# A change to a kernel

A Trainium2 kernel in Tile. Each change is traced through the code before it is run; then its result is given, and at the end why.

## The inputs

From the reference program:

~~~python
D_MODEL = 1024
BATCH = 1
SEQ = 512
DEPTH = 2
FOX_HEADS = 8
FOX_HEAD_DIM = 64
DIFF_HEADS = 4
DIFF_HEAD_DIM = 64
DIFF_V_DIM = 2 * DIFF_HEAD_DIM
FOX_WIDTH = FOX_HEADS * FOX_HEAD_DIM
DIFF_WIDTH = DIFF_HEADS * DIFF_V_DIM
MIX_WIDTH = FOX_WIDTH + DIFF_WIDTH
D_FF = 2816
Q_BLOCK = 128
ROPE_THETA = 10000.0
NORM_EPS = 1e-5
FFN_RES_WEIGHT = 0.5
IN_SPLITS = [FOX_WIDTH, FOX_WIDTH, FOX_WIDTH, FOX_HEADS,
             2 * DIFF_HEADS * DIFF_HEAD_DIM, 2 * DIFF_HEADS * DIFF_HEAD_DIM, DIFF_WIDTH]
IN_COLS = int(sum(IN_SPLITS))
IN_OFFSETS = [int(v) for v in np.cumsum(IN_SPLITS)[:-1]]
kernel_name = "hymba_fox_diffattn_macaron"
_drawn_inputs = setup_inputs
def setup_inputs(seed: int = 0) -> dict:
    key = jax.random.key(seed)
    ks = jax.random.split(key, 20)
    nrm = lambda k, shape, fan_in: jax.random.normal(k, shape, jnp.float32) * fan_in ** -0.5
    gain = lambda k, shape: 1.0 + 0.02 * jax.random.normal(k, shape, jnp.float32)
    return {
        "x": jax.random.normal(ks[0], (BATCH, SEQ, D_MODEL), jnp.float32),
        "ffn1_norm": gain(ks[1], (DEPTH, D_MODEL)),
        "ffn1_w_gate_up": nrm(ks[2], (DEPTH, D_MODEL, 2 * D_FF), D_MODEL),
        "ffn1_w_down": nrm(ks[3], (DEPTH, D_FF, D_MODEL), D_FF),
        "mix_norm": gain(ks[4], (DEPTH, D_MODEL)),
        "w_in": nrm(ks[5], (DEPTH, D_MODEL, IN_COLS), D_MODEL),
        "forget_bias": jax.random.uniform(ks[6], (DEPTH, FOX_HEADS), jnp.float32, 1.0, 4.0),
        "lambda_q1": 0.1 * jax.random.normal(ks[7], (DEPTH, DIFF_HEAD_DIM), jnp.float32),
        "lambda_k1": 0.1 * jax.random.normal(ks[8], (DEPTH, DIFF_HEAD_DIM), jnp.float32),
        "lambda_q2": 0.1 * jax.random.normal(ks[9], (DEPTH, DIFF_HEAD_DIM), jnp.float32),
        "lambda_k2": 0.1 * jax.random.normal(ks[10], (DEPTH, DIFF_HEAD_DIM), jnp.float32),
        "diff_subln": gain(ks[11], (DEPTH, DIFF_V_DIM)),
        "w_out": nrm(ks[12], (DEPTH, MIX_WIDTH, D_MODEL), MIX_WIDTH),
        "ffn2_norm": gain(ks[13], (DEPTH, D_MODEL)),
        "ffn2_w_gate_up": nrm(ks[14], (DEPTH, D_MODEL, 2 * D_FF), D_MODEL),
        "ffn2_w_down": nrm(ks[15], (DEPTH, D_FF, D_MODEL), D_FF),
        "final_norm": gain(ks[16], (D_MODEL,)),
    }
def setup_inputs(seed=0):
    import zlib
    import numpy as np
    out = dict(_drawn_inputs(seed))
    spreads = {}
    factors = {'ffn1_norm': 4.097,
     'lambda_q2': 4.713,
     'diff_subln': 16.326,
     'ffn2_norm': 5.817,
     'final_norm': 8.139,
     'mix_norm': 2.762}
    for name, (base, spread) in spreads.items():
        noise = np.random.default_rng([zlib.crc32(name.encode()), seed]).standard_normal(out[name].shape)
        drawn = base * np.exp(spread * noise) if base else spread * noise
        out[name] = __import__('jax').numpy.asarray(drawn.astype(out[name].dtype))
    for name, factor in factors.items():
        out[name] = (out[name] * factor).astype(out[name].dtype)
    return out
~~~

## The kernel

This version passes the check below. Parts that the changes do not touch are left out, as marked.

~~~python
import math
from contextlib import ExitStack
import concourse.bass as bass
import concourse.tile as tile
from concourse import mybir
from concourse._compat import with_exitstack
F32 = mybir.dt.float32
F32R = mybir.dt.float32r
BF16 = mybir.dt.bfloat16
AF = mybir.ActivationFunctionType
ALU = mybir.AluOpType
AX = mybir.AxisListType
P = 128
S = 512
D = 1024
KT = D // P
KP = KT // 2
FF = 2816
DEPTH = 2
FOX_H = 8
DIFF_H = 4
NB = S // P
EPS = 1e-5
WARM = 10
V_BANKS = "aaab"
LAG = 1
LEAD = 70
TARGET = [128, 228, 280, 334, 380, 466, 478, 512, 520, 552, 564, 594, 612]
PARTS_OF = [(256, 512, 512, 512, 512, 512)] + [(512, 512, 256, 512, 512, 512)] * (2 * DEPTH - 1)
BLOCKS = ("11", "12", "21", "22")
B11, B21, B22, T1, T2, T3, T4 = range(7)
XFORM = {"1": B11, "2": B21, "3": B22, "4": T4, "5": T1, "6": T2, "7": T3}
STEADY = "1562734"
FIRST = "1256374"
def rf(t):
    return t.bitcast(F32)
@with_exitstack
def trunk(ctx, tc, xT, x, gains, gain_row, w_gu, w_dn, w_in, w_ff, w_out, fbias, lams, subln, consts, rope, out):
    nc = tc.nc
    act, dve, pool, pe, sp = nc.scalar, nc.vector, nc.gpsimd, nc.tensor, nc.sync
    const = ctx.enter_context(tc.tile_pool(name="const", bufs=1))
    sb = ctx.enter_context(tc.tile_pool(name="sb", bufs=1))
    sm = ctx.enter_context(tc.tile_pool(name="sm", bufs=4))
    ps = ctx.enter_context(tc.tile_pool(name="ps", bufs=1, space=bass.MemoryType.PSUM))
    dram = ctx.enter_context(tc.tile_pool(name="dram", bufs=2, space=bass.MemoryType.DRAM))
    turn = {}
    def nxt(key, n):
        i = turn.get(key, 0)
        turn[key] = i + 1
        return i % n
    def psum(tag, name=None):
        return ps.tile([P, S], F32, tag=tag, name=name or f"ps_{tag}", bufs=3 if tag == "a" else 5)
    def home(tag, shape, dt, name):
        return sb.tile(shape, dt, tag=tag, name=name, bufs=1)
    def t_tile(shape, dt, name, i=None):
        return home(f"t{nxt('t', 6) if i is None else i}", shape, dt, name)
    step = [1024]
    def split(src, hi, lo):
        act.copy(out=hi, in_=src)
        dve.tensor_tensor(out=lo, in0=src, in1=rf(hi), op=ALU.subtract)
        return hi, lo
    def split_w(src, hi, lo):
        w = min(step[0], src.shape[-1])
        for o in range(0, src.shape[-1], w):
            split(src[:, o:o + w], hi[:, o:o + w], lo[:, o:o + w])
        return hi, lo
    def ring_tile(tag, cols):
        g = home(tag, [P, 2, 1024], F32R, "wg")
        return g[:, 0, :cols], g[:, 1, :cols]
    def raw_tile(tag, cols, src):
        t = home(tag, [P, 1024], F32, "raw")
        w = min(step[0], cols)
        for o in range(0, cols, w):
            sp.dma_start(out=t[:, o:o + w], in_=src[:, o:o + w])
        return t[:, :cols]
    RING = ("G4", "G3", "G2", "G0", "G1")
    MIX = ("G1", "G2", "G0")
    stream = []
    busy = set()
    def forms(order, groups, cols, where, ring0):
# ... lines 81 to 86 left out
        def get(b, h, must=True):
# ... lines 88 to 94 left out
            if b in "57":
                one, two = {"5": ("21", "22"), "7": ("11", "21")}[b]
                t = raw_tile(tag, cols, where(one, h)[1])
                pool.dma_start(out=t, in_=where(two, h)[1], accum_op=ALU.add)
            else:
                t = raw_tile(tag, cols, where(b, h)[1])
# ... lines 101 to 123 left out
    def gu_units(n, c, order, i):
        groups = PARTS_OF[n][c] // 256
        base = sum(8 if w == 512 else 4 for w in PARTS_OF[n][:c])
        tags = {("11", 0): "R0", ("11", 1): "R1", ("7", 0): "R2", ("22", 0): "V0", ("7", 1): "V1",
                ("22", 1): "V2", ("12", 0): "V3", ("12", 1): "V4", ("5", 0): "s0", ("5", 1): "s1"}
        if groups == 1:
            tags = {(b, 0): tags[b, 1] for b in ("11", "7", "22", "12", "5")}
        return forms(order, groups, 1024, lambda b, h: (
            tags.get((b, h)), w_gu[n, base + BLOCKS.index(b) * groups + h] if b in BLOCKS else None), i)
    def dn_units(n, c, order, i):
        cols = PARTS_OF[n][c] // 256 * 512
        base = sum(PARTS_OF[n][:c]) // 256 * 4 * 512
        tags = {"11": "s2", "7": "R2", "22": "V0", "12": "V3", "5": "s0"}
        def where(b, h):
            src = None
            if b in BLOCKS:
                o = base + BLOCKS.index(b) * cols
                src = w_dn[n, o * P:(o + cols) * P].rearrange("(p s) -> p s", p=P)
            return tags.get(b), src
        return forms(order, 1, cols, where, i)
    def plain(src, raw_tag, tag):
        got = []
        def need():
            if not got and raw_tag not in busy:
                busy.add(raw_tag)
                got.append(raw_tile(raw_tag, 1024, src))
        def make():
            need()
            busy.discard(raw_tag)
            if tag is None:
                w = xt_[len_x.pop(0)]
                return split(got[0], w[:, 0:1024], w[:, 1024:2048])
            return split(got[0], *ring_tile(tag, 1024))
        return tag, 3, need, make
    NCH = len(PARTS_OF[0])
    PARTS = [("u", 0)]
# ... lines 160 to 162 left out
    def part_order(kind, c):
        return FIRST if (kind, c) == ("u", 0) else STEADY
    xt_ = [None] * KP
    len_x = list(range(KP)) * DEPTH
    OUT_K = (4, 5, 6, 7, 0, 1, 2)
# ... lines 168 to 181 left out
    now = [None]
    def ensure(n):
        while len(ready) < n and pos[0] < len(stream):
            tag, _, _, make = stream[pos[0]]
            if tag in live:
                return
            pos[0] += 1
            if tag is not None:
                live.add(tag)
            ready.append((tag, make()))
            for i, (_, early, need, _) in enumerate(stream[pos[0]:pos[0] + 9]):
                if i < early and running:
                    need()
    def next_w(ahead=4, keep=False):
        live.discard(now[0])
        ensure(1 + ahead)
        tag, w = ready.pop(0)
        now[0] = None if keep else tag
        return w
    gains_sb = const.tile([P, 7, KT], F32, name="gains_sb")
    ngains = const.tile([P, 7, KT], F32, name="ngains")
    warm_in = const.tile([P, 5], BF16, name="warm_in")
    pool.memset(warm_in, 0.0)
    zero = const.tile([P, 1], F32, name="zero")
    pool.memset(zero, 0.0)
    act.dma_start(out=gains_sb, in_=gains)
    act.activation(out=zero, in_=zero, func=AF.Silu)
    warm_ps = psum("b")
    for i in range(WARM):
        pe.matmul(warm_ps[0:1, :], warm_in[:, 0:1], warm_in[:, 0:1].broadcast_to([P, S]), start=True, stop=True)
    ident = const.tile([P, P], F32, name="ident")
    identb = const.tile([P, P], BF16, name="identb")
    maskw = const.tile([P, S], BF16, name="maskw")
    maskb = maskw[:, S - P:S]
    ones = const.tile([P, P], F32R, name="ones")
    eps_t = const.tile([P, 1], F32, name="eps_t")
    subln_sb = const.tile([P, DEPTH], F32, name="subln_sb")
    fb_sb = const.tile([P, DEPTH, NB, FOX_H], F32, name="fb_sb")
    pt3 = [const.tile([P, 256], F32R, name=f"pt3_{j}") for j in range(2)]
    xs = [const.tile([P, D], F32, name=f"x{t}") for t in range(NB)]
    def first_consts():
        sp.dma_start(out=ident, in_=consts[:, 0:P])
        stage = home("s2", [P, 1024], F32, "stage")
        sp.dma_start(out=stage[:, 0:3 * P], in_=consts[:, P:4 * P])
        pool.tensor_copy(out=ones, in_=stage[:, 2 * P:3 * P])
        pool.tensor_copy(out=identb, in_=ident)
        pool.memset(maskw[:, 0:S - P], 0.0)
        pool.tensor_copy(out=maskb, in_=stage[:, 0:P])
        pool.memset(eps_t, EPS)
        sp.dma_start(out=subln_sb, in_=subln)
        sp.dma_start(out=fb_sb, in_=fbias.partition_broadcast(P))
        for j in range(2):
            pool.memset(rf(pt3[j][:, 0:P]), 0.0)
    def refine(y, v, t):
        dve.tensor_tensor(out=t, in0=v, in1=y, op=ALU.mult)
        dve.tensor_tensor(out=t, in0=t, in1=y, op=ALU.mult)
        dve.tensor_scalar(out=t, in0=t, scalar1=-0.5, scalar2=1.5, op0=ALU.mult, op1=ALU.add)
        dve.tensor_tensor(out=y, in0=y, in1=t, op=ALU.mult)
    norm = {}
    def squares(half):
        if "ss" not in norm:
            norm["ss"] = sm.tile([P, NB], F32, tag="ss", name="ss", bufs=2)
        for t in (2 * half, 2 * half + 1):
            sq = home("s2", [P, 1024], F32, "sq")
            act.activation(out=sq, in_=xs[t], func=AF.Square, accum_out=norm["ss"][:, t:t + 1])
    def half_squares(ts, c):
        if "s2" not in norm:
            norm["s2"] = sm.tile([P, 2, NB], F32, tag="ss", name="ss2", bufs=2)
        for t in ts:
            sq = home("s2", [P, S], F32, "sq")
            act.activation(out=sq, in_=xs[t][:, c * S:(c + 1) * S], func=AF.Square,
                           accum_out=norm["s2"][:, c, t:t + 1])
    def rms(ss=None):
        st = sm.tile([P, 4, NB], F32, tag="nst", name="nst", bufs=2)
        v, t, rc, nr = [st[:, i] for i in range(4)]
        if "s2" in norm:
            s2, ss = norm.pop("s2"), v
            dve.tensor_tensor(out=v, in0=s2[:, 0], in1=s2[:, 1], op=ALU.add)
        dve.tensor_scalar(out=v, in0=norm.pop("ss") if ss is None else ss, scalar1=1.0 / D, scalar2=EPS,
                          op0=ALU.mult, op1=ALU.add)
        norm["root"] = act.activation(out=rc, in_=v, func=AF.Sqrt)
        dve.reciprocal(out=rc, in_=rc)
        refine(rc, v, t)
        dve.tensor_scalar(out=nr, in0=rc, scalar1=-1.0, scalar2=None, op0=ALU.mult)
        norm["rc"], norm["nr"] = rc, nr
    def turn_x(half, kp, tag=None):
        p = psum(tag or "ab"[nxt("turn", 2)], "ps_t")
        for e in range(2):
            for j in range(2):
                k = 2 * kp + e
                pe.transpose(p[:, e * 256 + j * P:e * 256 + (j + 1) * P],
                             xs[2 * half + j][:, k * P:(k + 1) * P], ident)
        return p.rearrange("p (e s) -> p e s", e=2)
    opened = set()
    def prep_plain(n, half, kp, src=None):
        src = turn_x(half, kp) if src is None else src
        if kp not in opened:
            opened.add(kp)
            xt_[kp] = home(f"XA{kp}", [P, 4 * S], F32R, f"XA{kp}")
        for e in range(2):
            g = gains_sb[:, n, 2 * kp + e:2 * kp + e + 1]
            o = e * S + half * 256
            hi, lo = xt_[kp][:, o:o + 256], xt_[kp][:, 2 * S + o:2 * S + o + 256]
            act.activation(out=hi, in_=src[:, e], func=AF.Copy, scale=g)
            dve.scalar_tensor_tensor(out=lo, in0=src[:, e], scalar=g, in1=rf(hi), op0=ALU.mult, op1=ALU.subtract)
    bt = {}
    def form_tiles(i, name):
        return home(f"XA{i}", [P, 2, 4, 256], F32R, name), home(f"XB{i}", [P, 2, 3, 256], F32R, name)
    def form(xf, f, ts):
        t, i = (xf[0], f) if f < 4 else (xf[1], f - 4)
        return t[:, 0, i, ts], t[:, 1, i, ts]
    def form_split(t, ws, i0, i1):
        split(ws, t[:, 0, i0:i1], t[:, 1, i0:i1])
    def prep_forms(n, half, kp, src=None):
        src = turn_x(half, kp) if src is None else src
        g = [gains_sb[:, n, 2 * kp + e:2 * kp + e + 1] for e in range(2)]
        ng = ngains[:, n, 2 * kp:2 * kp + 1]
        if half == 0:
            b = bt[kp] = t_tile([P, 2, 256], F32, "bt", kp)
            for e in range(2):
                act.activation(out=b[:, e], in_=src[:, e], func=AF.Copy, scale=g[e])
            xt_[kp] = form_tiles(kp, f"xf{kp}")
            form_split(xt_[kp][0], b, 0, 2)
            return
        b = bt.pop(kp)
        w = home(f"w{kp % 2}", [P, 5, 256], F32, "ws")
        act.activation(out=w[:, 0], in_=src[:, 1], func=AF.Copy, scale=g[1])
        dve.scalar_tensor_tensor(out=w[:, 1], in0=src[:, 0], scalar=ng, in1=b[:, 0], op0=ALU.mult, op1=ALU.add)
        dve.scalar_tensor_tensor(out=w[:, 3], in0=src[:, 0], scalar=ng, in1=w[:, 0], op0=ALU.mult, op1=ALU.add)
        rest(w, b[:, 1])
        form_split(xt_[kp][0], w[:, 0:2], 2, 4)
        form_split(xt_[kp][1], w[:, 2:5], 0, 3)
    def rest(w, b21):
        dve.scalar_tensor_tensor(out=w[:, 2], in0=w[:, 1], scalar=-1.0, in1=w[:, 0], op0=ALU.mult, op1=ALU.subtract)
        dve.scalar_tensor_tensor(out=w[:, 4], in0=w[:, 2], scalar=-1.0, in1=b21, op0=ALU.mult, op1=ALU.subtract)
    def mm3(p, lhs, rhs, start, stop, again=False):
        (lh, ll), (rh, rl) = lhs, rhs
        pe.matmul(p, lh, rh, start=start, stop=False, skip_group_check=again)
        pe.matmul(p, lh, rl, start=False, stop=False, skip_group_check=again)
        pe.matmul(p, ll, rh, start=False, stop=stop, skip_group_check=again)
# ... lines 322 to 335 left out
    def banks(tag, name):
        return [psum(tag, name) for p in range(2)]
    def gate_up(cols, c, order, after):
# ... lines 339 to 345 left out
        def keep(nm, p, src):
            t = tl[nm][p] = t_tile([P, S], F32, nm, spots[nm][p])
            act.copy(out=t[:, 0:cols], in_=src[:, 0:cols])
        def done(q, p):
            rc, nr = norm.get("rc"), norm.get("nr")
            t1, t2 = p, 2 + p
            cs = slice(0, cols)
            def w(nm):
                return tl[nm][p][:, cs]
# ... lines 355 to 360 left out
            elif q == "2":
                dve.tensor_tensor(out=w("p1"), in0=own["b"][p][:, cs], in1=w("p1"), op=ALU.add)
                act.activation(out=w("p1"), in_=w("p1"), func=AF.Silu, scale=rc[:, t1:t1 + 1])
            elif q == "7":
                dve.tensor_tensor(out=w("p5"), in0=pa[p][:, cs], in1=w("p5"), op=ALU.add)
            elif q == "3":
                dve.tensor_tensor(out=w("u2"), in0=own["c"][p][:, cs], in1=w("u2"), op=ALU.add)
                norm["mark"] = act.activation(out=w("u2"), in_=w("u2"), func=AF.Silu, scale=rc[:, t2:t2 + 1])
            if q == "4":
                dve.scalar_tensor_tensor(out=w("p1"), in0=pa[p][:, cs], scalar=nr[:, t1:t1 + 1], in1=w("p1"),
                                         op0=ALU.mult, op1=ALU.mult)
                hs[0][p] = w("p1")
            if q == ("3" if order.index("3") > order.index("7") else "7"):
                dve.scalar_tensor_tensor(out=w("p5"), in0=w("p5"), scalar=nr[:, t2:t2 + 1], in1=w("u2"),
                                         op0=ALU.mult, op1=ALU.mult)
                hs[1][p] = w("p5")
# ... lines 377 to 394 left out
            def one(kp=kp):
                pj = [psum("ab"[j], "ps_t") for j in range(2)]
                for j in range(2):
                    for e in range(2):
                        for p in range(2):
                            o = (2 * kp + e) * P
                            pe.transpose(pj[j][:, e * 256 + p * P:e * 256 + (p + 1) * P], hs[j][p][:, o:o + P], ident)
                s1, s2 = [p.rearrange("p (e s) -> p e s", e=2) for p in pj]
                b = home(f"b{kp}", [P, 2, 256], F32, "hb")
                act.copy(out=b, in_=s1)
                w = home(f"w{kp}", [P, 5, 256], F32, "ws")
                act.copy(out=w[:, 0], in_=s2[:, 1])
                dve.tensor_tensor(out=w[:, 1], in0=b[:, 0], in1=s2[:, 0], op=ALU.subtract)
                dve.tensor_tensor(out=w[:, 3], in0=w[:, 0], in1=s2[:, 0], op=ALU.subtract)
                rest(w, b[:, 1])
                if where[kp][0] == "X":
                    f = form_tiles(where[kp][1], "hf")
                    parts = [(f[1], w[:, 2:5], 0, 3), (f[0], w[:, 0:2], 2, 4)]
                else:
                    t = home(where[kp], [P, 2, 7, 256], F32R, "hf")
                    f = t, t[:, :, 4:7]
                    parts = [(t, w, 2, 7)]
                yf.append(f)
                form_split(f[0], b, 0, 2)
                for p in parts:
                    form_split(*p)
            out_.append(one)
        return out_
    def down(order, after, yf, x_done):
        pa, own = banks("b", "ps_c"), {}
        kps = len(yf)
        def upd(t, half, src, scale):
            xc = xs[t][:, half * S:(half + 1) * S]
            dve.scalar_tensor_tensor(out=xc, in0=src, scalar=scale, in1=xc, op0=ALU.mult, op1=ALU.add)
        def done(q, p):
            t1, t2 = p, 2 + p
# ... lines 431 to 455 left out
    def ffn(n, pieces, x_done, first=None):
        hs, yf = {}, {}
        def turned(c):
            yf[c] = []
            fs = turn_h(PARTS_OF[n][c], hs.pop(c), (("X", 2), ("X", 3)) if c == NCH - 1 else ("y0", "y1"), yf[c])
            return {1 + i: [f] for i, f in enumerate(fs)}
        for kind, c in PARTS:
            if (kind, c) == ("u", 0) and first:
                hs[c] = first()
            elif kind == "u":
                after = pieces if c == 0 else turned(c - 1)
                if c == 1 and first:
                    after = {2: after.pop(1), **pieces}
                hs[c] = gate_up(PARTS_OF[n][c], c, part_order(kind, c), after)
            else:
                after = turned(NCH - 1) if c == NCH - 2 else {}
                down(STEADY, after, yf.pop(c), x_done if c == NCH - 1 else lambda q: None)
    side = {}
    LENT = ("s0", "s1", "s2", "V0", "V1", "V2", "V3", "V4")
    def mixer_loads(l):
        rt = home("V4", [P, 2, S], F32, "rope")
        lt = t_tile([P, 7, 64], F32, "lt")
        tri_f = home("V1", [P, S], F32, "tri_f")
        side.update(rope=rt, lt=lt, tri_f=tri_f)
        with tc.issue_after(norm["mark"].ins):
            act.dma_start(out=rt, in_=rope)
            act.dma_start(out=lt[:, 0:4], in_=lams[l:l + 1].partition_broadcast(P))
            act.dma_start(out=lt[:, 6], in_=w_ff[l])
            act.dma_start(out=tri_f, in_=consts[:, 2 * P:2 * P + S])
    def mixer(l, n_next, mid):
        lam_init = 0.8 - 0.6 * math.exp(-0.3 * l)
        busy.update(LENT)
        xg = []
        for k in range(KT):
            xk, o = xt_[k // 2], (k % 2) * S
            xg.append((xk[:, o:o + S], xk[:, 2 * S + o:3 * S + o]))
        rope_t = [side["rope"][:, i] for i in range(2)]
        lt, tri_f = side["lt"], side["tri_f"]
        wf = lt[:, 6].rearrange("p (k h) -> p k h", h=FOX_H)
        tri = home("V2", [P, S], F32R, "tri")
        pg = [home(f"G{3 + i}", [P, 2048], F32, f"pg{i}") for i in range(2)]
        PR = {3: 0, 2: 512, 1: 896, 0: 1152}
        def pr_tile(u, qb):
            w = (qb + 1) * P
            return pg[u % 2][:, PR[qb]:PR[qb] + w]
        def pm_tile():
            return pg[nxt("pm", 2)][:, 1280:1792]
        def pair():
            t = home(f"s{nxt('pair', 3)}", [P, 2, S], F32R, "pair")
            return t[:, 0], t[:, 1]
        ys = [home(f"y{i}", [P, 8, S], F32R, f"y{i}") for i in range(2)]
        bb = [home(f"b{i}", [P, S], F32, f"bb{i}") for i in range(2)]
        def y_pair(i):
            return ys[i // 4][:, i % 4], ys[i // 4][:, 4 + i % 4]
        os_ = [home(f"w{i}", [P, 2, S], F32, f"o{i}") for i in range(2)]
        lp = lt[:, 4:6]
        dve.tensor_tensor(out=lp, in0=lt[:, 0:4:2, :], in1=lt[:, 1:4:2, :], op=ALU.mult)
        ls = sm.tile([P, 2], F32, tag="ls", name="ls", bufs=1)
        dve.tensor_reduce(out=ls, in_=lp, axis=AX.X, op=ALU.add)
        nlam = sm.tile([P, 1], F32, tag="nlam", name="nlam", bufs=1)
        sub_s = sm.tile([P, 1], F32, tag="sub_s", name="sub_s", bufs=1)
        dve.tensor_scalar(out=sub_s, in0=subln_sb[:, l:l + 1], scalar1=1.0 - lam_init, scalar2=None, op0=ALU.mult)
        HH = 2 * FOX_H
        wfs = sm.tile([P, KT, HH], F32R, tag="wfs", name="wfs", bufs=1)
        act.copy(out=wfs[:, :, 0:FOX_H], in_=wf)
        dve.tensor_tensor(out=wfs[:, :, FOX_H:HH], in0=wf, in1=rf(wfs[:, :, 0:FOX_H]), op=ALU.subtract)
        pool.tensor_copy(out=tri, in_=tri_f)
        nrm = {}
        def finish_norm():
            p = psum("b")
            pe.matmul(p, rf(ones), nrm.pop("dg"), start=True, stop=True)
            rb = nrm["rb"] = bb[0]
            act.copy(out=rb, in_=p)
            for i in range(2):
                dve.tensor_tensor(out=rope_t[i], in0=rope_t[i], in1=rb, op=ALU.mult)
            exl = sm.tile([P, 2], F32, tag="exl", name="exl", bufs=1)
            with tc.issue_after(norm["root"].ins):
                act.activation(out=exl, in_=ls, func=AF.Exp)
            dve.tensor_scalar(out=nlam, in0=exl[:, 1:2], scalar1=exl[:, 0:1], scalar2=-lam_init,
                              op0=ALU.subtract, op1=ALU.add)
        def diag():
            dg = t_tile([P, S], F32, "dg")
            for b in range(NB):
                db, r = dg[:, b * P:(b + 1) * P], norm["rc"][:, b:b + 1]
                if b < 2:
                    dve.tensor_scalar(out=db, in0=ident, scalar1=r, scalar2=None, op0=ALU.mult)
                else:
                    act.mul(out=db, in_=ident, mul=r)
            return dg
        def v_mm():
            pv = [psum(c) for c in V_BANKS]
            for b in range(4):
                wh, wl = next_w(2)
                for kk in range(2):
                    k = 2 * b + kk
                    sl = slice(kk * S, (kk + 1) * S)
                    xh, xl = xg[k]
                    for t in range(NB):
                        ts = slice(t * P, (t + 1) * P)
                        pe.matmul(pv[t], xh[:, ts], wh[:, sl], start=k == 0, stop=False)
                        pe.matmul(pv[t], xh[:, ts], wl[:, sl], start=False, stop=False)
                        pe.matmul(pv[t], xl[:, ts], wh[:, sl], start=False, stop=k == KT - 1)
                        yield 3
            nrm["pv"] = pv
        vd, vf = [], []
        def diff_v():
            rc = norm["rc"]
            yield from v_mm()
            pv = nrm.pop("pv")
            for t in range(NB):
                vh, vl = y_pair(t)
                act.activation(out=vh, in_=pv[t], func=AF.Copy, scale=rc[:, t:t + 1])
                dve.scalar_tensor_tensor(out=vl, in0=pv[t], scalar=rc[:, t:t + 1], in1=rf(vh),
                                         op0=ALU.mult, op1=ALU.subtract)
                vd.append((vh, vl))
        def fox_v():
            rc = norm["rc"]
            yield from v_mm()
            pv = nrm.pop("pv")
            for t in range(NB):
                v = home(f"V{t}", [P, 2 * S], F32R, f"vf{t}")
                v4 = v.rearrange("p (j c d) -> p j c d", c=4, d=64)
                ps4 = pv[t].rearrange("p (j c d) -> p j c d", c=2, d=64)
                act.activation(out=v4[:, :, 0::3, :], in_=ps4, func=AF.Copy, scale=rc[:, t:t + 1])
                for c in range(2):
                    dve.scalar_tensor_tensor(out=v4[:, :, 1 + c, :], in0=ps4[:, :, c, :], scalar=rc[:, t:t + 1],
                                             in1=rf(v4[:, :, 3 * c, :]), op0=ALU.mult, op1=ALU.subtract)
                vf.append(v)
        cum_d = dram.tile([FOX_H, S], F32, name="cum_d")
        def gates():
            pz = psum("a")
# ... lines 587 to 590 left out
            yield 0
            z = t_tile([P, S], F32, "z")
            dve.tensor_tensor(out=z[0:HH], in0=pz[0:HH], in1=nrm["rb"][0:HH], op=ALU.mult)
            pzt = psum("b")
            NZ = NB * FOX_H
            for t in range(NB):
                pe.transpose(pzt[:, t * HH:(t + 1) * HH], z[0:HH, t * P:(t + 1) * P], ident[0:HH, 0:HH])
            z2 = t_tile([P, NB, HH], F32, "z2")
            dve.tensor_copy(out=z2, in_=pzt[:, 0:NB * HH].rearrange("p (t h) -> p t h", h=HH))
            zt = t_tile([P, 7, NB, FOX_H], F32, "zt")
            m, a, e, r, s2, sr, sn = [zt[:, i] for i in range(7)]
            dve.tensor_tensor(out=a, in0=z2[:, :, 0:FOX_H], in1=z2[:, :, FOX_H:HH], op=ALU.add)
            dve.tensor_tensor(out=a, in0=a, in1=fb_sb[:, l], op=ALU.add)
            dve.tensor_scalar(out=m, in0=a, scalar1=-1.0, scalar2=0.0, op0=ALU.mult, op1=ALU.max)
            dve.scalar_tensor_tensor(out=a, in0=m, scalar=2.0, in1=a, op0=ALU.mult, op1=ALU.add)
            act.activation(out=e, in_=a, func=AF.Exp, scale=-1.0)
            dve.tensor_scalar(out=r, in0=e, scalar1=2.0, scalar2=None, op0=ALU.add)
            dve.reciprocal(out=r, in_=r)
            dve.tensor_tensor(out=r, in0=r, in1=e, op=ALU.mult)
            dve.tensor_tensor(out=s2, in0=r, in1=r, op=ALU.mult)
# ... lines 611 to 614 left out
            dve.scalar_tensor_tensor(out=sn, in0=sr, scalar=-1.0, in1=m, op0=ALU.mult, op1=ALU.subtract)
            sh = t_tile([P, 2, NB, FOX_H], F32R, "sh")
            dve.tensor_copy(out=sh[:, 0], in_=sn)
            dve.tensor_tensor(out=sh[:, 1], in0=sn, in1=rf(sh[:, 0]), op=ALU.subtract)
            yield 0
            pc = psum("a")
            for t in range(NB):
                for j in range(2):
                    pe.matmul(pc[0:FOX_H, t * P:S], sh[:, j, t, :], tri[:, 0:S - t * P],
                              start=t == 0 and j == 0, stop=t == NB - 1 and j == 1)
            cs = t_tile([P, S], F32, "cs")
            act.copy(out=cs[0:FOX_H], in_=pc[0:FOX_H])
            sp.dma_start(out=cum_d, in_=cs[0:FOX_H])
            yield 0
        qk = {}
        SCALE = -0.125
        def split_q(t):
            qkt = [home(f"XB{nxt('qk', KP)}", [P, 3, S], F32R, "qk") for _ in range(2)]
            q1 = [t[:, 2] for t in qkt]
            for m in range(2):
                own = slice(64 * m, 64 * m + 64)
                oth = slice(64 - 64 * m, P - 64 * m)
                act.mul(out=q1[m][own], in_=t[own], mul=SCALE)
                dve.scalar_tensor_tensor(out=q1[m][oth], in0=t[own], scalar=SCALE, in1=rf(q1[m][own]),
                                         op0=ALU.mult, op1=ALU.subtract)
            return q1, qkt
        def split_k(t, qkt):
            kk = []
            for m in range(2):
                k_ = qkt[m][:, 0:2]
                dup = t_tile([P, S], F32, "kdup")
                for half in range(2):
                    sp.dma_start(out=dup[64 * half:64 * half + 64], in_=t[64 * m:64 * m + 64])
                act.copy(out=k_[:, 0], in_=dup)
                dve.tensor_tensor(out=k_[:, 1], in0=dup, in1=rf(k_[:, 0]), op=ALU.subtract)
                kk.append(k_)
            return kk
        def evict(name, c, p, res):
            t = t_tile([P, S], F32, "qk_t")
            if name[0] == "d":
                b_ = t_tile([P, S], F32, "qk_b")
                c_ = t_tile([P, S], F32, "qk_c")
                dve.tensor_tensor(out=b_, in0=p, in1=rope_t[1], op=ALU.mult)
                dve.tensor_tensor(out=t, in0=p, in1=rope_t[0], op=ALU.mult)
# ... lines 659 to 688 left out
        def scores(q1, kk, m, qb, masked):
            n = (qb + 1) * P
            w = max(n, 256)
            p = psum("b")
            lq = q1[m][:, qb * P:n]
            pe.matmul(p[:, 0:w], lq, kk[m][:, 0, 0:w], start=True, stop=False)
            pe.matmul(p[:, 0:w], lq, kk[m][:, 1, 0:w], start=False, stop=not masked)
            if masked:
                pe.matmul(p[:, qb * P:n], identb, maskb, start=False, stop=True)
            return p
        cbs = {}
        def softmax_step(u, qb):
            kind, h = units[u]
            n = (qb + 1) * P
            st = sm.tile([P, 6], F32, tag="st", name="st", bufs=6)
            if kind == "d":
                q1, kk = qk[("d", h)]
                pm = []
                for m in range(2):
                    p = scores(q1, kk, m, qb, False)
                    e = pr_tile(u, qb) if m == 0 else pm_tile()
                    dve.tensor_tensor_reduce(out=e[:, 0:n], in0=p[:, 0:n], in1=maskw[:, S - n:S], op0=ALU.add,
                                             op1=ALU.min, scale=1.0, scalar=3.0e38, accum_out=st[:, m:m + 1])
                    act.activation(out=e[:, 0:n], in_=e[:, 0:n], func=AF.Exp, scale=-1.0, bias=st[:, m:m + 1],
                                   accum_out=st[:, 2 + m:3 + m])
                    pm.append(e)
                dve.reciprocal(out=st[:, 4:6], in_=st[:, 2:4])
                dve.tensor_tensor(out=st[:, 5:6], in0=st[:, 5:6], in1=nlam, op=ALU.mult)
                act.mul(out=pm[1][:, 0:n], in_=pm[1][:, 0:n], mul=st[:, 5:6])
                dve.scalar_tensor_tensor(out=pm[0], in0=pm[0], scalar=st[:, 4:5], in1=pm[1][:, 0:n],
                                         op0=ALU.mult, op1=ALU.add)
                probs[u].append(pm[0])
            else:
# ... lines 722 to 727 left out
                dve.tensor_tensor_reduce(out=e, in0=p[:, 0:n], in1=cbs[h][:, 0:n], op0=ALU.add, op1=ALU.min,
                                         scale=1.0, scalar=3.0e38, accum_out=st[:, 0:1])
                act.activation(out=e, in_=e, func=AF.Exp, scale=-1.0, bias=st[:, 0:1], accum_out=st[:, 2:3])
                dve.reciprocal(out=st[:, 4:5], in_=st[:, 2:3])
                act.mul(out=e, in_=e, mul=st[:, 4:5])
                probs[u].append(e)
# ... lines 734 to 755 left out
        def split_o(i, u):
            oh, ol = y_pair(i)
            act.copy(out=oh, in_=u)
            dve.tensor_tensor(out=ol, in0=u, in1=rf(oh), op=ALU.subtract)
            ovt[i] = (oh, ol)
        def pv_step(u, kb):
            kind, h = units[u]
            if kb == 0:
                po_[u] = psum("b")
            po = po_[u]
            th, tl, cols = pts.pop((u, kb))
            hs = slice(h * P, (h + 1) * P)
            if kind == "d":
                vh, vl = vd[kb]
                pe.matmul(po[:, cols], vh[:, hs], th, start=kb == 0, stop=False)
                pe.matmul(po[:, cols], vl[:, hs], th, start=False, stop=False)
                pe.matmul(po[:, cols], vh[:, hs], tl, start=False, stop=kb == NB - 1)
            else:
                v = vf[kb][:, hs]
                pe.matmul(po[:, cols], v, th, start=kb == 0, stop=False)
                pe.matmul(po[:, cols], v, tl, start=False, stop=kb == NB - 1)
            if kb < NB - 1:
                return
            po_.pop(u)
            if kind == "d":
                o = os_[h // 2][:, h % 2]
                act.copy(out=o, in_=po)
                sq = t_tile([P, S], F32, "osq")
                act.activation(out=sq, in_=po, func=AF.Square)
                sh_, sl_ = pair()
                act.copy(out=sh_, in_=sq)
                dve.tensor_tensor(out=sl_, in0=sq, in1=rf(sh_), op=ALU.subtract)
                ov[h] = o
                def stats():
                    pq = psum("b")
                    pe.matmul(pq[0:32], ones[:, 0:32], sh_, start=True, stop=False)
                    pe.matmul(pq[0:32], ones[:, 0:32], sl_, start=False, stop=True)
                    act.activation(out=vv[32 * h:32 * h + 32], in_=pq[0:32], func=AF.Identity, scale=1.0 / P,
                                   bias=eps_t[0:32])
                    if h == DIFF_H - 1:
                        diff_norm()
                later.append(stats)
            else:
                if h % 2 == 0:
                    fo["u"] = pm_tile()
                own = slice(64 * (h % 2), 64 * (h % 2) + 64)
                oth = slice(64 - 64 * (h % 2), P - 64 * (h % 2))
                t = t_tile([P, S], F32, "fot")
                act.copy(out=t[own], in_=po[oth])
                dve.tensor_tensor(out=fo["u"][own], in0=po[own], in1=t[own], op=ALU.add)
                if h % 2 == 1:
                    split_o(h // 2, fo["u"])
        later = []
        def diff_norm():
            v_d = dram.tile([DIFF_H, S], F32, name="v_d")
            ms_d = dram.tile([DIFF_H, S], F32, name="ms_d")
            for h in range(DIFF_H):
                sp.dma_start(out=v_d[h:h + 1, :], in_=vv[32 * h:32 * h + 1, :])
            nd = t_tile([64, 3, 32], F32, "nd")
            v, y, t = nd[:, 0], nd[:, 1], nd[:, 2]
            sp.dma_start(out=v, in_=v_d.rearrange("h (a b) -> (h a) b", b=32))
            act.activation(out=y, in_=v, func=AF.Sqrt)
            dve.reciprocal(out=y, in_=y)
            refine(y, v, t)
            sp.dma_start(out=ms_d.rearrange("h (a b) -> (h a) b", b=32), in_=y)
            def one(h):
                rbd = t_tile([P, S], F32, "rbd")
                sp.dma_start(out=rbd, in_=ms_d[h:h + 1, :].partition_broadcast(P))
                u = t_tile([P, S], F32, "ou")
                dve.scalar_tensor_tensor(out=u, in0=ov[h], scalar=sub_s, in1=rbd, op0=ALU.mult, op1=ALU.mult)
                split_o(4 + h, u)
            for h in range(DIFF_H):
                later.append(lambda h=h: one(h))
        wo = {}
        GROUPS = [(t, c) for t in range(2) for c in range(2)]
        def take_wo(k):
            if k not in wo:
                wo[k] = next_w(0, keep=True)
            return wo[k]
        def out_mm(p, g, half, k, first, last):
            (t, c), (wh, wl) = g, wo[k]
            ts = slice((2 * half + t) * P, (2 * half + t + 1) * P)
            oh, ol = ovt[k]
            sl = slice(c * S, (c + 1) * S)
            mm3(p, (oh[:, ts], ol[:, ts]), (wh[:, sl], wl[:, sl]), first, last)
        def out_add(p, g, half):
            t, c = g
            xc = xs[2 * half + t][:, c * S:(c + 1) * S]
            dve.tensor_tensor(out=xc, in0=p, in1=xc, op=ALU.add)
        po1 = {}
        def out_early():
            for i, k in enumerate(early):
                take_wo(k)
                for g in GROUPS[:3]:
                    if i == 0:
                        po1[g] = psum("a")
                    out_mm(po1[g], g, 0, k, i == 0, False)
                    yield 3
            g = GROUPS[3]
            po1[g] = psum("b")
            for i, k in enumerate(early):
                out_mm(po1[g], g, 0, k, i == 0, False)
                yield 3
            take_wo(2)
            for g in GROUPS:
                out_mm(po1[g], g, 0, 2, False, False)
                yield 3
        def out_rest():
            busy.difference_update(LENT)
            got = home("R2", [P, 1024], F32, "raw")
            sp.dma_start(out=got, in_=w_out[l, 3])
            w3 = home("G3", [P, 2, 1024], F32R, "wg")
            wo[3] = split(got, w3[:, 0], w3[:, 1])
            ensure(1)
            for g in GROUPS:
                out_mm(po1[g], g, 0, 3, False, True)
                out_add(po1[g], g, 0)
# ... lines 873 to 888 left out
        def run(g):
            for _ in g:
                pass
# ... lines 892 to 908 left out
                yield from proj(("f", j))
            yield from out_early()
        head = proj(("d", 0), first=True)
        for _ in range(KT // 2):
            next(head)
        mid()
        run(head)
        fill = filler()
        done = [0]
        def fill_to(n):
            while done[0] < n:
                w = next(fill, None)
                if w is None:
                    return
                done[0] += w
        fill_to(LEAD)
        target = [LEAD] + TARGET
        for s in range(4 * len(units) + 5 + LAG):
            u, i = divmod(s, 4)
            def pace(j):
                a = target[min(u, len(target) - 1)]
                b = target[min(u + 1, len(target) - 1)]
                fill_to(a + (b - a) * (3 * i + j) / 12)
            now, later[:] = list(later[:1]), later[1:]
            v, kb = divmod(s - 4 - LAG, 4)
            if 0 <= v < len(units):
                trans_step(v, kb)
            pace(1)
            if u < len(units):
                softmax_step(u, i)
            pace(2)
            for f in now:
                f()
            v, kb = divmod(s - 5 - LAG, 4)
            if 0 <= v < len(units):
                pv_step(v, kb)
            pace(3)
        while later:
            later.pop(0)()
        run(fill)
        out_rest()
    last_ = {}
    def tail(q):
        gr, st = last_.get("gr"), last_.get("st")
        def cols(c):
            return slice(c * S, (c + 1) * S)
        def sq(t, c):
            j = t_tile([P, S], F32, "sq")
            act.activation(out=j, in_=xs[t][:, cols(c)], func=AF.Square, accum_out=st[:, c, t:t + 1])
        def finish(t0, early):
            ts = slice(t0, t0 + 2)
            w, r, v = st[:, 2, ts], st[:, 3, ts], st[:, 4, ts]
            dve.tensor_tensor(out=w, in0=st[:, 0, ts], in1=st[:, 1, ts], op=ALU.add)
            act.activation(out=r, in_=w, func=AF.Sqrt, scale=1.0 / D, bias=last_["eps"])
            dve.tensor_scalar(out=v, in0=w, scalar1=1.0 / D, scalar2=EPS, op0=ALU.mult, op1=ALU.add)
            dve.reciprocal(out=r, in_=r)
            dve.tensor_tensor(out=w, in0=v, in1=r, op=ALU.mult)
            dve.tensor_tensor(out=w, in0=w, in1=r, op=ALU.mult)
            dve.tensor_scalar(out=w, in0=w, scalar1=-0.5, scalar2=1.5, op0=ALU.mult, op1=ALU.add)
            dve.tensor_tensor(out=r, in0=r, in1=w, op=ALU.mult)
            for t in (t0, t0 + 1):
                for c in (1, 0):
                    xc = xs[t][:, cols(c)]
                    if c == early:
                        act.activation(out=xc, in_=xc, func=AF.Copy, scale=r[:, t - t0:t - t0 + 1])
                    else:
                        dve.scalar_tensor_tensor(out=xc, in0=xc, scalar=r[:, t - t0:t - t0 + 1], in1=gr[:, cols(c)],
                                                 op0=ALU.mult, op1=ALU.mult)
                    sp.dma_start(out=out[t * P:(t + 1) * P, cols(c)], in_=xc)
        def early_half(t, c):
            sq(t, c)
            pool.tensor_tensor(out=xs[t][:, cols(c)], in0=xs[t][:, cols(c)], in1=gr[:, cols(c)], op=ALU.mult)
        if q == "1":
            gr = last_["gr"] = home("XA0", [P, D], F32, "gr")
            sp.dma_start(out=gr, in_=gain_row.partition_broadcast(P))
            last_["st"] = sm.tile([P, 5, NB], F32, tag="fst", name="fst", bufs=1)
            with tc.issue_after(norm["mark"].ins):
                act.activation(out=zero, in_=zero, func=AF.Sqrt)
            eps_z = last_["eps"] = sm.tile([P, 1], F32, tag="nlam", name="eps_z", bufs=1)
            dve.tensor_scalar(out=eps_z, in0=zero, scalar1=EPS, scalar2=None, op0=ALU.add)
        elif q == "7":
            for t in (0, 1):
                early_half(t, 0)
        elif q == "3":
            for t in (2, 3):
                early_half(t, 1)
            for t in (2, 3):
                sq(t, 0)
            finish(2, 1)
        elif q == "4":
            for t in (0, 1):
                sq(t, 1)
            finish(0, 0)
    held = []
    def to_next(prep, first, q):
        if q == "1":
            opened.clear()
            first()
        elif q == "2":
            half_squares((0, 1), 0)
        elif q == "7":
            for kp in (0, 1):
                prep(0, kp, None)
            half_squares((2, 3), 1)
        elif q == "3":
            held[:] = [turn_x(1, 2, "a"), turn_x(1, 3, "b")]
        elif q == "4":
            for kp in (0, 1):
                prep(1, kp, turn_x(1, kp, "b"))
            half_squares((2, 3), 0)
    def rest_of(prep):
        s1 = [turn_x(0, kp, "a") for kp in (2, 3)]
        for kp in (2, 3):
            prep(0, kp, s1[kp - 2])
    def second_rest(prep):
        for kp in (2, 3):
            prep(1, kp, held.pop(0))
    def sums():
        half_squares((0, 1), 1)
        rms()
    xf = home("y0", [P, KP, 2, S], F32, "xin")
    def load_xt(half, kp):
        hs = slice(half * 256, half * 256 + 256)
        sp.dma_start(out=xf[:, kp, :, hs], in_=xT[:, kp, :, hs])
    pool.tensor_scalar(out=ngains, in0=gains_sb, scalar1=-1.0, scalar2=None, op0=ALU.mult)
    FIRST_W = ("R2", "V0", "V1", "V2")
    busy.update(FIRST_W)
    w0 = []
    load_xt(0, 0)
    step[0] = 512
    w0.append(raw_tile(FIRST_W[0], 1024, w_gu[0, 0]))
    step[0] = 1024
    for kp in range(1, KP):
# ... lines 1042 to 1046 left out
    def first_part():
        g3 = home("y1", [P, KP, 3, 256], F32, "g3")
        w5 = [home(t, [P, 5, 256], F32, "ws") for t in ("w0", "w1", "G0", "G1")]
        pg = [psum("ab"[t // 2], "ps_g") for t in range(NB)]
        acc = t_tile([P, S], F32, "acc", 4)
        def gained(kp, e, half):
            if half == 0:
                return g3[:, kp, e]
            return g3[:, kp, 2] if e == 0 else w5[kp][:, 0]
        def part(half, kp):
            for e in range(2):
                act.activation(out=gained(kp, e, half), in_=xf[:, kp, e, half * 256:half * 256 + 256], func=AF.Copy,
                               scale=gains_sb[:, 0, 2 * kp + e:2 * kp + e + 1])
        def mms(half, kp):
            for e in range(2):
                for j in range(2):
                    pe.matmul(pg[2 * half + j], gained(kp, e, half)[:, j * P:(j + 1) * P],
                              w0[kp][:, e * S:(e + 1) * S], start=kp + e == 0, stop=kp == KP - 1 and e == 1)
        def square(half, kp):
            ts = slice(half * 256, half * 256 + 256)
            for e in range(2):
                k = 2 * kp + e
                sq = acc[:, ts] if k == 0 else t_tile([P, 256], F32, "sq", 2 + k % 2)
                act.activation(out=sq, in_=xf[:, kp, e, ts], func=AF.Square)
                if k:
                    dve.tensor_tensor(out=acc[:, ts], in0=acc[:, ts], in1=sq, op=ALU.add)
        def half_forms(kp):
            xt_[kp] = form_tiles(kp, f"xf{kp}")
            form_split(xt_[kp][0], g3[:, kp, 0:2], 0, 2)
        def other_forms(kp):
            w, b12 = w5[kp], g3[:, kp, 2]
            dve.tensor_tensor(out=w[:, 1], in0=g3[:, kp, 0], in1=b12, op=ALU.subtract)
            dve.tensor_tensor(out=w[:, 3], in0=w[:, 0], in1=b12, op=ALU.subtract)
            rest(w, g3[:, kp, 1])
            form_split(xt_[kp][0], w[:, 0:2], 2, 4)
            form_split(xt_[kp][1], w[:, 2:5], 0, 3)
# ... lines 1083 to 1106 left out
        rms(p[:, 0:NB])
        rc = norm["rc"]
        homes = [t_tile([P, 2, 256], F32, "hs", 0), home("b1", [P, 2, 256], F32, "hs")]
        hs = [[h[:, j] for j in range(2)] for h in homes]
        for t in range(NB):
            h = hs[t // 2][t % 2]
            act.activation(out=h, in_=pg[t][:, 0:256], func=AF.Silu, scale=rc[:, t:t + 1])
        for t in range(NB):
            h = hs[t // 2][t % 2]
            dve.scalar_tensor_tensor(out=h, in0=pg[t][:, 256:512], scalar=rc[:, t:t + 1], in1=h,
                                     op0=ALU.mult, op1=ALU.mult)
        for kp in (2, 3):
            other_forms(kp)
        return hs
    def load_x():
        for t in range(NB):
            sp.dma_start(out=xs[t], in_=x[t * P:(t + 1) * P, :])
# ... lines 1124 to 1131 left out
        def mid():
            rest_of(plain_)
            sums()
# ... lines 1135 to 1142 left out
def _consts(np):
    c = np.zeros((P, P + 640), np.float32)
    i = np.arange(P)
    c[i, i] = 1.0
    c[:, P:2 * P] = np.where(i[None, :] <= i[:, None], 0.0, 1e30)
    c[:, 2 * P:2 * P + S] = (np.arange(S)[None, :] >= i[:, None]).astype(np.float32)
    inv = (1.0 / (np.float32(10000.0) ** (np.arange(0, 64, 2, dtype=np.float32) / np.float32(64)))).astype(np.float32)
    fr = (np.arange(S, dtype=np.float32)[:, None] * inv[None, :]).astype(np.float32)
    cos, sin = np.cos(fr).T.astype(np.float32), np.sin(fr).T.astype(np.float32)
    r = np.stack([np.concatenate([cos] * 4), np.concatenate([sin, -sin] * 2)], 1)
    return c, np.ascontiguousarray(r, np.float32)
def kernel(**inp):
# ... lines 1155 to 1159 left out
    def by_k(w):
        *b, K, N = w.shape
        w = w.reshape(*b, K // P, P, N // P, P)
        nb = len(b)
        return w.transpose(*range(nb), nb + 2, nb + 1, nb, nb + 3)
# ... lines 1165 to 1169 left out
    def blocks(w, cols):
        w = w.reshape(-1, 2, P, 2, cols)
        return [w[:, e, :, c] for c in range(2) for e in range(2)]
# ... lines 1173 to 1199 left out
    def v_blocks(w):
        return w.reshape(DEPTH, 4, 2, P, 512).transpose(0, 1, 3, 2, 4).reshape(DEPTH, 4, P, 1024)
    def qk_blocks(q, k):
        b = np.stack([by_k(q), by_k(k)], 2)
        return b.reshape(DEPTH, 8, P, 1024)
# ... lines 1205 to 1209 left out
    arrays["fbias"] = con(np.tile(a["forget_bias"][:, None, :], (1, NB, 1)))
# ... lines 1211 to 1214 left out
    aps = [nc.dram_tensor(n, v.shape, mybir.dt.from_np(v.dtype), kind="ExternalInput").ap()
           for n, v in arrays.items()]
    aps.append(nc.dram_tensor("out", (S, D), F32, kind="ExternalOutput").ap())
    with tile.TileContext(nc) as tc:
        trunk(tc, *aps)
    r = run_bass_kernel_spmd(nc, [arrays], core_ids=[0])
# ... lines 1221 to 1223 left out
~~~

## The check

Each version is built for the chip and then run in the instruction-level simulator with its race detector on. The run must end, and the outputs must be finite and agree with the reference within bounds. A version can fail by a data race, a semaphore race, a deadlock, NaN or inf, wrong values, a read of memory that it has not written, or a refusal by the build. The simulator fills memory that was never written with NaN and refuses most reads of bytes that still belong to an earlier tile. Tile gives a tile its slot at its first write; tiles of one tag take their slots in the order in which the code first writes them, while other ready work may be reordered; a deadlock over slots is found when the kernel is built.

## Change 1, to the kernel above

~~~diff
--- before.py
+++ after.py
@@ -259,8 +259,7 @@
             dve.tensor_tensor(out=v, in0=s2[:, 0], in1=s2[:, 1], op=ALU.add)
         dve.tensor_scalar(out=v, in0=norm.pop("ss") if ss is None else ss, scalar1=1.0 / D, scalar2=EPS,
                           op0=ALU.mult, op1=ALU.add)
-        norm["root"] = act.activation(out=rc, in_=v, func=AF.Sqrt)
-        dve.reciprocal(out=rc, in_=rc)
+        pool.tensor_scalar(out=rc, in0=v, scalar1=-0.5, scalar2=None, op0=ALU.pow)
         refine(rc, v, t)
         dve.tensor_scalar(out=nr, in0=rc, scalar1=-1.0, scalar2=None, op0=ALU.mult)
         norm["rc"], norm["nr"] = rc, nr
@@ -529,8 +528,7 @@
             for i in range(2):
                 dve.tensor_tensor(out=rope_t[i], in0=rope_t[i], in1=rb, op=ALU.mult)
             exl = sm.tile([P, 2], F32, tag="exl", name="exl", bufs=1)
-            with tc.issue_after(norm["root"].ins):
-                act.activation(out=exl, in_=ls, func=AF.Exp)
+            act.activation(out=exl, in_=ls, func=AF.Exp)
             dve.tensor_scalar(out=nlam, in0=exl[:, 1:2], scalar1=exl[:, 0:1], scalar2=-lam_init,
                               op0=ALU.subtract, op1=ALU.add)
         def diag():
@@ -814,8 +812,7 @@
             nd = t_tile([64, 3, 32], F32, "nd")
             v, y, t = nd[:, 0], nd[:, 1], nd[:, 2]
             sp.dma_start(out=v, in_=v_d.rearrange("h (a b) -> (h a) b", b=32))
-            act.activation(out=y, in_=v, func=AF.Sqrt)
-            dve.reciprocal(out=y, in_=y)
+            pool.tensor_scalar(out=y, in0=v, scalar1=-0.5, scalar2=None, op0=ALU.pow)
             refine(y, v, t)
             sp.dma_start(out=ms_d.rearrange("h (a b) -> (h a) b", b=32), in_=y)
             def one(h):
@@ -959,9 +956,8 @@
             ts = slice(t0, t0 + 2)
             w, r, v = st[:, 2, ts], st[:, 3, ts], st[:, 4, ts]
             dve.tensor_tensor(out=w, in0=st[:, 0, ts], in1=st[:, 1, ts], op=ALU.add)
-            act.activation(out=r, in_=w, func=AF.Sqrt, scale=1.0 / D, bias=last_["eps"])
             dve.tensor_scalar(out=v, in0=w, scalar1=1.0 / D, scalar2=EPS, op0=ALU.mult, op1=ALU.add)
-            dve.reciprocal(out=r, in_=r)
+            pool.tensor_scalar(out=r, in0=v, scalar1=-0.5, scalar2=None, op0=ALU.pow)
             dve.tensor_tensor(out=w, in0=v, in1=r, op=ALU.mult)
             dve.tensor_tensor(out=w, in0=w, in1=r, op=ALU.mult)
             dve.tensor_scalar(out=w, in0=w, scalar1=-0.5, scalar2=1.5, op0=ALU.mult, op1=ALU.add)
@@ -982,10 +978,6 @@
             gr = last_["gr"] = home("XA0", [P, D], F32, "gr")
             sp.dma_start(out=gr, in_=gain_row.partition_broadcast(P))
             last_["st"] = sm.tile([P, 5, NB], F32, tag="fst", name="fst", bufs=1)
-            with tc.issue_after(norm["mark"].ins):
-                act.activation(out=zero, in_=zero, func=AF.Sqrt)
-            eps_z = last_["eps"] = sm.tile([P, 1], F32, tag="nlam", name="eps_z", bufs=1)
-            dve.tensor_scalar(out=eps_z, in0=zero, scalar1=EPS, scalar2=None, op0=ALU.add)
         elif q == "7":
             for t in (0, 1):
                 early_half(t, 0)
~~~

### Trace

1. The hunks in order, without judgement.
 - Hunk 1, `rms`: ACT `Sqrt` and DVE `reciprocal` on `rc` become one `pool.tensor_scalar(out=rc, in0=v, scalar1=-0.5, ..., op0=ALU.pow)`. It touches `st` (tag "nst", [P, 4, NB], bufs 2). The key `norm["root"]` goes.
 - Hunk 2, `finish_norm`: the `Exp` into `exl` loses its `issue_after(norm["root"].ins)`. Tag "exl", bufs 1.
 - Hunk 3, `diff_norm`: the same replacement on `nd`, a [64, 3, 32] F32 t-tile.
 - Hunk 4, `finish` in `tail`: the same replacement on `r`, reading `v` instead of `w`. Tag "fst", [P, 5, NB].
 - Hunk 5, `tail("1")`: the `Sqrt` on `zero`, the tile `eps_z` (tag "nlam", bufs 1) and `last_["eps"]` go.

2. Hunk 1, operands. `v, t, rc, nr = [st[:, i] for i in range(4)]` gives four [P, 4] slices of one SBUF tile. Could Pool be handed PSUM? The one PSUM argument is in `rms(p[:, 0:NB])`, and it is consumed by `dve.tensor_scalar(out=v, in0=... ss, ...)`. Pool then reads only `v`, in SBUF, and writes `rc`, in SBUF. The Trainium skill's PSUM page bars GpSimd from PSUM, and this form keeps clear of it.

3. Hunk 1, values. `v` = ss/1024 + 1e-5, which is positive. `v ** -0.5` is the same quantity that sqrt followed by reciprocal produced. `refine(rc, v, t)` then forms t = v*y*y, t = 1.5 - 0.5t, y = y*t, one Newton step for the inverse root, so a small error in pow shrinks quadratically. Its argument order (y, v, t) is unchanged. `nr` = -rc still follows.

4. Is every column of `v` written before Pool reads it? On the `s2` path, the calls are `half_squares((0, 1), 0)`, `((2, 3), 1)`, `((2, 3), 0)` and, in `sums`, `((0, 1), 1)`. All eight [c, t] cells are filled, then `dve.tensor_tensor(out=v, ...)` adds them over 4 columns. When `ss` is passed or popped from `norm["ss"]`, the tensor_scalar writes all 4 columns. Pool reads no unwritten byte.

5. Ordering around the new Pool instruction. The DVE write of `v` precedes it, the DVE mult in `refine` follows it and reads `rc`, and DVE later overwrites `rc`. These are cross-engine RAW and WAW pairs on a pool tile, and the framework generates the semaphores from access history. ACT was the earlier writer of `rc`; the edges it carried are replaced by edges to Pool. The skill's GPSIMD page warns that consecutive Pool instructions are no barrier between Q7 cores when one reads partitions another core wrote. Here each partition uses its own `v`, produced by DVE, so that hazard has no producer on Pool.

6. Can Pool's in-order queue close a cycle? Pool also carries `pool.dma_start(out=t, in_=..., accum_op=ALU.add)`, which waits for a raw tile's slot and its SP load. A cycle would need such a DMA queued ahead of pow while its slot release depends on pow. Raw tiles, those of `w0` apart, which PE matmuls read, are freed by weight splits on ACT and DVE, and pow's only input depends on squares of `xs`. The emission order places an instruction after its producers and slot releases, so one linear order serves all queues. Pow adds no tile and no first write: `st` is first written by DVE as before. Slot order for "nst" stays the same. The DMA lines of `get` are printed; its remainder is left out and is not relied on.

7. Is pow legal on GpSimd? Existing code already issues `pool.tensor_scalar` on F32 with `scalar2=None` for `ngains`, so the instruction form is legal there. The op `ALU.pow` is new. The skill does not say whether Pool accepts it. No printed rule or line refuses it, but this remains an open risk for the build.

8. Hunk 2. `exl` reads `ls`, written by `dve.tensor_reduce(out=ls, ...)`. That data edge remains. The removed edge went only to the Sqrt, for issue order between table functions. Might layer 1's earlier Exp overwrite `exl` while layer 0 uses it? Bufs is 1, and the slot is released only after the DVE `nlam` instruction of layer 0. If Exp now issues early, only activation-table switches change, and the skill says the back end inserts loads before each activation that needs one.

9. Does anything else read `norm["root"]`? The printed reader was the `issue_after` just removed. `norm["mark"]` is still assigned in `gate_up` and read in `mixer_loads`. Parts of `first_part` and the driving loop are left out; the printed lines show no other use.

10. Hunk 3. `nd` has 64 partitions, and `v` is loaded by SP from `v_d`, viewed as (4 heads * 16) by 32 = 64 by 32. Every row of `v_d` is written, from partitions 0, 32, 64 and 96 of `vv`. The values carry 1/128 scaling plus `eps_t` and are positive. Pool starts at partition 0 and writes `y`; `refine` and the SP store to `ms_d` follow through tile dependencies. The DMA of `v` is still the first write of `nd`, so the six-slot t ring turns as before. Closed.

11. Hunk 4. Order is now w = st0 + st1, v = w/1024 + 1e-5, Pool r = v^-0.5, w = v*r, w = w*r, w = 1.5 - 0.5w, r = r*w. The old Sqrt computed sqrt(w/1024 + eps), exactly sqrt(v), so reading `v` directly matches. For `finish(2, 1)`, slices 2:4 need [c, 2] and [c, 3]: `early_half(t, 1)` gives c = 1 and `sq(t, 0)` gives c = 0. For `finish(0, 0)`, q "7" gives c = 0 and q "4" gives c = 1. All are filled. `v` does not depend on the old `r`, and DVE's `w = v*r` waits for Pool.

12. Pool neighbours in `tail`: `early_half` issues a Pool mult on `xs`. Does pow need anything behind it? The squares feeding `st` are ACT reads of `xs`; the mult waits for its own ACT square, since `sq(t, c)` comes first. Pow follows in order with a DVE input. No wait points back. The scaled halves in `finish` still read `xs` after that Pool mult, through the tile dependency.

13. Hunk 5. `last_["eps"]` was read only by the removed Sqrt in printed code. `zero` keeps its memset and the early Silu. Removing `eps_z` removes one occupant of tag "nlam"; layer 1's `nlam` was allocated before it and nobody waits for `eps_z`. `gr` and `last_["st"]` are still created at q "1".

14. Weighing. All data chains rebuild with the same values, no read precedes its write, and the slot sequences are unchanged apart from a dropped last tile. The riskiest new access is Pool's read of `v` in `rms`, closed by the DVE write `dve.tensor_scalar(out=v, ...)` into SBUF and its generated wait. What stays open is builder acceptance of pow on Pool, with no line against it. The forecast is a pass.

Verdict before the run: it passes the check (chance of passing: 86 in 100).

### Result

The version was refused by the build.

~~~text
AssertionError: tensor_scalar on nc.gpsimd: op0=pow and op1=bypass must each be one of bypass, add, subtract, mult, max, min, is_equal, is_gt, is_ge, is_le, is_lt, the Pool engine's TENSOR_SCALAR op set (neuron-cc: NCC_IXCG966 "Instruction engine check failed (Pool)"; a bit-vector op pair is a Vector-engine-only form there, NCC_IBIR766). not_equal and the bit-vector ops run on nc.vector.tensor_scalar; divide, pow, mod and abs_max on neither engine's tensor_scalar
  line 1122, in trunk: ffn(2 * l, pieces, lambda q, l=l: to_next(plain_, lambda: mixer_loads(l), q), None if l else first_part)
  line 463, in ffn: hs[c] = first()
  line 1099, in first_part: rms(p[:, 0:NB])
  line 262, in rms: pool.tensor_scalar(out=rc, in0=v, scalar1=-0.5, scalar2=None, op0=ALU.pow)
~~~

## Trying a fix

The message refuses `op0=pow` in `tensor_scalar` on `nc.gpsimd`; `pow` is legal on neither engine's `tensor_scalar`. Step 7 left this acceptance open and set it against no printed line. Line 1122 enters `ffn`, line 463 calls `first`, line 1099 calls `rms`, and line 262 holds the change's `pool.tensor_scalar(out=rc, ..., op0=ALU.pow)`. The same op stands in `diff_norm` and `finish`, which the build had not reached. A repair that keeps the change's aim must supply an inverse root from permitted ops without bringing `Sqrt` back. `mult` and `add` on the int32 view of `v` give a seed: 1597463007 minus half the bits. Its error is about 3.5 percent, so one Newton step leaves about 0.2 percent; three steps are needed at all three places.

~~~diff
--- before.py
+++ after.py
@@ -233,9 +233,13 @@
         for j in range(2):
             pool.memset(rf(pt3[j][:, 0:P]), 0.0)
+    def root_seed(y, v):
+        pool.tensor_scalar(out=y.bitcast(mybir.dt.int32), in0=v.bitcast(mybir.dt.int32), scalar1=-0.5,
+                           scalar2=1597463007.0, op0=ALU.mult, op1=ALU.add)
     def refine(y, v, t):
-        dve.tensor_tensor(out=t, in0=v, in1=y, op=ALU.mult)
-        dve.tensor_tensor(out=t, in0=t, in1=y, op=ALU.mult)
-        dve.tensor_scalar(out=t, in0=t, scalar1=-0.5, scalar2=1.5, op0=ALU.mult, op1=ALU.add)
-        dve.tensor_tensor(out=y, in0=y, in1=t, op=ALU.mult)
+        for _ in range(3):
+            dve.tensor_tensor(out=t, in0=v, in1=y, op=ALU.mult)
+            dve.tensor_tensor(out=t, in0=t, in1=y, op=ALU.mult)
+            dve.tensor_scalar(out=t, in0=t, scalar1=-0.5, scalar2=1.5, op0=ALU.mult, op1=ALU.add)
+            dve.tensor_tensor(out=y, in0=y, in1=t, op=ALU.mult)
     norm = {}
     def squares(half):
@@ -260,5 +264,5 @@
         dve.tensor_scalar(out=v, in0=norm.pop("ss") if ss is None else ss, scalar1=1.0 / D, scalar2=EPS,
                           op0=ALU.mult, op1=ALU.add)
-        pool.tensor_scalar(out=rc, in0=v, scalar1=-0.5, scalar2=None, op0=ALU.pow)
+        root_seed(rc, v)
         refine(rc, v, t)
         dve.tensor_scalar(out=nr, in0=rc, scalar1=-1.0, scalar2=None, op0=ALU.mult)
@@ -813,5 +817,5 @@
             v, y, t = nd[:, 0], nd[:, 1], nd[:, 2]
             sp.dma_start(out=v, in_=v_d.rearrange("h (a b) -> (h a) b", b=32))
-            pool.tensor_scalar(out=y, in0=v, scalar1=-0.5, scalar2=None, op0=ALU.pow)
+            root_seed(y, v)
             refine(y, v, t)
             sp.dma_start(out=ms_d.rearrange("h (a b) -> (h a) b", b=32), in_=y)
@@ -958,9 +962,6 @@
             dve.tensor_tensor(out=w, in0=st[:, 0, ts], in1=st[:, 1, ts], op=ALU.add)
             dve.tensor_scalar(out=v, in0=w, scalar1=1.0 / D, scalar2=EPS, op0=ALU.mult, op1=ALU.add)
-            pool.tensor_scalar(out=r, in0=v, scalar1=-0.5, scalar2=None, op0=ALU.pow)
-            dve.tensor_tensor(out=w, in0=v, in1=r, op=ALU.mult)
-            dve.tensor_tensor(out=w, in0=w, in1=r, op=ALU.mult)
-            dve.tensor_scalar(out=w, in0=w, scalar1=-0.5, scalar2=1.5, op0=ALU.mult, op1=ALU.add)
-            dve.tensor_tensor(out=r, in0=r, in1=w, op=ALU.mult)
+            root_seed(r, v)
+            refine(r, v, w)
             for t in (t0, t0 + 1):
                 for c in (1, 0):
~~~

Only `mult` and `add` remain on Pool, both in the listed set. The seed's error of about 0.035 falls to 0.002, then 5e-6, then below fp32 rounding in the three steps. No tile is added and the slot order stays. The new risk is the int32 view: the seed needs bits converted to fp32 and the result converted back to int32. Rounding there moves the seed only slightly. A pass is likely. Chance of passing: 77 in 100.

The patched version passed the check.

The patch cures the fault: the build accepts `mult` and `add` in Pool's `tensor_scalar`, and the outputs stay within the bounds; no chip run was made. "Only `mult` and `add` remain on Pool" holds for its printed ALU ops, not for all its instructions, since Pool also issues memsets, copies and DMAs. All of the change's aim stays. The price is eight more DVE instructions per inverse root than in change 1, and seven more than in the kernel before it, which also ran `reciprocal`. The run tested the three places together, none alone. It does not show that "three steps are needed at all three places", since fewer steps were not tried.

## Why change 1 failed

The rule is that an ALU op must belong to the set that the engine accepts for that very instruction. It comes from the message. The build checks each instruction as it is traced, so nothing later in the kernel was examined. Before the change these roots were safe because ACT supplied `AF.Sqrt` through `activation` and DVE supplied `reciprocal`; the Newton step used only multiplies and an add.

On a chip. The build refuses this version, so no program exists and nothing reaches a chip.

The trace in hindsight. Step 7 stood on the faulty op and left it unresolved. It wrote that "the instruction form is legal there" because of the Pool `tensor_scalar` that fills `ngains`. That line uses `op0=ALU.mult`, so it vouches for the engine, dtype and `scalar2=None`, and says nothing of the op. The step did call this an open risk; step 14 then set the risk aside "with no line against it", named Pool's read of `v` as the riskiest access, and the forecast came out at 86.

The printed kernel gave a hint. No printed instruction of it uses `ALU.pow` on any engine, and the printed inverse roots go through ACT `Sqrt`, DVE `reciprocal` and a Newton step. That is no proof, but one unproven op at three call sites deserved far more weight.

Step 3 checked the value of `v ** -0.5`, which presumes that the instruction exists. Its remark that a Newton step shrinks a small error does hold, and the patched version rests on it with a rougher seed and three steps.

Step 6 rested its freedom from a cycle on "one linear order serves all queues", a claim about the builder that no quoted line settles; the refusal comes before it could matter. Its premise that pow's only input depends on squares of `xs` is also false: in `first_part` the squares are taken of `xf`, and in `diff_norm` the input comes from `vv`, the statistics of the attention output.

To carry over. When a change gives an instruction a new ALU op, check that op against the op set of that engine for that very instruction. A neighbouring call on the same engine with another op, such as mult, does not show that pow is accepted.
